# A change to a kernel

A Trainium2 kernel in Tile for eight cores. Each change is traced through the code before it is run; then its result is given, and at the end why.

## The inputs

From the reference program:

~~~python
D_MODEL = 1024
BATCH = 1
SEQ = 512
DEPTH = 1
MEM_LEN = 256
MOBA_HEADS = 8
MOBA_HEAD_DIM = 64
MOBA_BLOCK = 256
MOBA_TOPK = 3
FOX_HEADS = 8
FOX_HEAD_DIM = 64
MEM_HEADS = 4
MEM_HEAD_DIM = 128
Q_BLOCK = 128
ROPE_THETA = 500000.0
ROPE_FRACTION_DIV = 4
N_BRANCHES = 3
D_FF = ((-((-8 * D_MODEL) // 3)) + 255) // 256 * 256
NORM_EPS = 1e-6
MOBA_WIDTH = MOBA_HEADS * MOBA_HEAD_DIM
FOX_WIDTH = FOX_HEADS * FOX_HEAD_DIM
MEM_WIDTH = MEM_HEADS * MEM_HEAD_DIM
IN_SIZES = (MOBA_WIDTH,) * 3 + (FOX_WIDTH,) * 3 + (FOX_HEADS, MEM_WIDTH) + (D_MODEL,) * N_BRANCHES
D_IN = sum(IN_SIZES)
kernel_name = "hybrid_moba_fox_memory_layer"
_drawn_inputs = setup_float32
def setup_float32(seed: int = 0) -> dict:
    key = jax.random.key(0)
    ks = jax.random.split(key, 24)
    L = DEPTH
    def normal(k, shape, scale):
        return jax.random.normal(k, shape, jnp.float32) * scale
    def gain(k, shape):
        return 1.0 + 0.1 * jax.random.normal(k, shape, jnp.float32)
    return {
        "x": normal(ks[0], (BATCH, SEQ, D_MODEL), 1.0),
        "mem": normal(ks[1], (BATCH, MEM_LEN, D_MODEL), 1.0),
        "g_mix": gain(ks[2], (L, D_MODEL)),
        "w_in": normal(ks[3], (L, D_MODEL, D_IN), D_MODEL ** -0.5),
        "b_forget": 4.0 + 0.5 * jax.random.normal(ks[4], (L, FOX_HEADS), jnp.float32),
        "g_q_moba": gain(ks[5], (L, MOBA_HEAD_DIM)),
        "g_k_moba": gain(ks[6], (L, MOBA_HEAD_DIM)),
        "g_q_fox": gain(ks[7], (L, FOX_HEAD_DIM)),
        "g_k_fox": gain(ks[8], (L, FOX_HEAD_DIM)),
        "g_q_mem": gain(ks[9], (L, MEM_HEAD_DIM)),
        "g_k_mem": gain(ks[10], (L, MEM_HEAD_DIM)),
        "g_mem": gain(ks[11], (L, D_MODEL)),
        "w_mem_kv": normal(ks[12], (L, D_MODEL, 2 * MEM_WIDTH), D_MODEL ** -0.5),
        "w_br_moba": normal(ks[13], (L, MOBA_WIDTH, D_MODEL), MOBA_WIDTH ** -0.5),
        "w_br_fox": normal(ks[14], (L, FOX_WIDTH, D_MODEL), FOX_WIDTH ** -0.5),
        "w_br_mem": normal(ks[15], (L, MEM_WIDTH, D_MODEL), MEM_WIDTH ** -0.5),
        "w_out": normal(ks[16], (L, D_MODEL, D_MODEL), D_MODEL ** -0.5),
        "g_ffn": gain(ks[17], (L, D_MODEL)),
        "w_gate": normal(ks[18], (L, D_MODEL, D_FF), D_MODEL ** -0.5),
        "w_up": normal(ks[19], (L, D_MODEL, D_FF), D_MODEL ** -0.5),
        "w_down": normal(ks[20], (L, D_FF, D_MODEL), D_FF ** -0.5),
    }
def setup_float32(seed=0):
    import zlib
    import numpy as np
    out = dict(_drawn_inputs(seed))
    spreads = {}
    factors = {'g_q_moba': 5.983,
     'g_k_moba': 5.891,
     'g_q_fox': 4.584,
     'g_k_fox': 4.977,
     'g_q_mem': 8.0,
     'g_k_mem': 8.0,
     'g_mem': 6.234}
    for name, (base, spread) in spreads.items():
        noise = np.random.default_rng([zlib.crc32(name.encode()), seed]).standard_normal(out[name].shape)
        drawn = base * np.exp(spread * noise) if base else spread * noise
        out[name] = jnp.asarray(drawn.astype(out[name].dtype))
    for name, factor in factors.items():
        out[name] = (out[name] * factor).astype(out[name].dtype)
    return out
def setup_inputs():
    return {k: jnp.asarray(v).astype(jnp.bfloat16) for k, v in setup_float32(0).items()}
~~~

## The kernel

This version passes the check below. Parts that the changes do not touch are left out, as marked.

~~~python
from contextlib import ExitStack
import ml_dtypes
import numpy as np
from concourse import mybir, bass
bf = mybir.dt.bfloat16
f32 = mybir.dt.float32
AF = mybir.ActivationFunctionType
OP = mybir.AluOpType
AX = mybir.AxisListType
G = [list(range(8))]
ALL = ("core_a", "core_b", "hbm")
EPS = 1e-6
def input_shard_spec():
    return {
        "w_br_moba": (None, None, ALL),
        "w_br_fox": (None, None, ALL),
        "w_br_mem": (None, None, ALL),
        "w_out": (None, None, ALL),
        "w_gate": (None, None, ALL),
        "w_up": (None, None, ALL),
        "w_down": (None, ALL, None),
    }
def kernel(tc, ins, outs):
    _body(tc, ins, outs)
def _body(tc, ins, outs):
    nc = tc.nc
    V, S, P, T = nc.vector, nc.scalar, nc.gpsimd, nc.tensor
    x, mem, w = ins["x"], ins["mem"], ins["w_in"]
    out = outs[0]
    S.preload_act_table_set("natural_log_exp_and_others")
    def after(a, *bs):
        for b in bs:
            tc.add_manual_dep(a.ins, b.ins.name, mybir.DependencyInfo(mybir.DependencyClass.NoSync, mybir.DependencyReason.DATA),
# ... lines 34 to 51 left out
    sb = es.enter_context(tc.sbuf_pool(name="sb", bufs=1))
    wk = es.enter_context(tc.sbuf_pool(name="wk", bufs=2))
    w1 = es.enter_context(tc.sbuf_pool(name="w1", bufs=1))
    banks = [es.enter_context(tc.psum_pool(name=f"bank{i}", bufs=1)) for i in range(8)]
    def bank(i, shape, dt=f32):
        return banks[i].tile(shape, dt, name=f"b{i}", tag="b")
    yall = [sb.tile([128, 8, 256], bf, name=f"yall{c}") for c in range(2)]
    ycall = sb.tile([128, 8, 256], bf, name="ycall")
    mall = [sb.tile([128, 8, 128], bf, name=f"ma{c}") for c in range(4)]
# ... lines 61 to 67 stand in the diff
        r = left.pop(0)
        inc = cc.remote_dma_broadcast_einops(dst, src, remote_sem=r, **{kind: pat})
        cc.wait_inc(r, inc, acquire=[dst])
    idt = sb.tile([128, 128], bf, name="idt")
    S.dma_start(out=idt[:], in_=cbd[:, 0:128])
    cbt = sb.tile([128, 4, 128], bf, name="cbt")
# ... lines 74 to 80 stand in the diff
    wmv = sb.tile([128, 8, 128], bf, name="wmv")
    wc = sb.tile([128, 8, 128], bf, name="wc")
    def cols(src, o, n):
# ... lines 84 to 91 stand in the diff
    pid = nc.sync.partition_id()
    pidv = nc.vector.partition_id()
    h2 = pid // 2
    for b in range(2):
        if b == 1:
            nc.sync.dma_start(out=wq[0][:, :, 192:193], in_=cols(w, pid + 3072, 1))
        for j in range(3):
            nc.sync.dma_start(out=wq[1 - b][:, :, j * 64:j * 64 + 64],
                              in_=cols(w, pid * 64 + (b * 3 + j) * 512, 64))
    bfo = sb.tile([128, 1], bf, name="bfo")
    nc.sync.dma_start(out=bfo[:], in_=ins["b_forget"][0:1, bass.ds(pid, 1)].to_broadcast([128, 1]))
    cft = sb.tile([128, 2, 4, 16], f32, name="cft")
    nc.sync.dma_start(out=cft[:].rearrange("p a b c -> p (a b c)"), in_=cfd[:, :])
    grope = sb.tile([128, 2, 16], bf, name="grope")
    nc.sync.dma_start(out=grope[:, 0, :], in_=ins["g_q_moba"][0:1, 0:16].to_broadcast([128, 16]))
# ... lines 107 to 114 stand in the diff
    nc.sync.dma_start(out=gmemb[:, 0, :], in_=ins["g_q_mem"][0:1, :].to_broadcast([128, 128]))
    nc.sync.dma_start(out=gmemb[:, 1, :], in_=ins["g_k_mem"][0:1, :].to_broadcast([128, 128]))
    nc.sync.dma_start(out=wmv[:], in_=cols(ins["w_mem_kv"], h2 * 128 + 512, 128))
    grA = sb.tile([16, 128], bf, name="grA")
    S.dma_start(out=grA[0:8, :], in_=ins["g_mix"][0].rearrange("(k p) -> k p", p=128))
    S.dma_start(out=grA[8:16, :], in_=ins["g_mem"][0].rearrange("(k p) -> k p", p=128))
    grB = sb.tile([10, 128], bf, name="grB")
    P.dma_start(out=grB[0:1, 64:128], in_=ins["g_q_moba"][0:1, :])
    P.dma_start(out=grB[0:1, 0:64], in_=ins["g_q_fox"][0:1, :])
    P.dma_start(out=grB[1:2, 64:128], in_=ins["g_k_moba"][0:1, :])
    P.dma_start(out=grB[1:2, 0:64], in_=ins["g_k_fox"][0:1, :])
    P.dma_start(out=grB[2:10, :], in_=ins["g_ffn"][0].rearrange("(k p) -> k p", p=128))
    wg = sb.tile([128, 8, 384], bf, name="wg")
    for b in range(3):
# ... lines 129 to 145 stand in the diff
    with tc.manual_schedule():
        wz = sb.tile([128, 512], bf, name="wz")
        V.memset(wz[:], 0.0)
        ones = sb.tile([128, 1], bf, name="ones")
        V.memset(ones[:], 1.0)
        sel = sb.tile([33, 128], bf, name="sel")
        V.memset(sel[:], 0.0)
# ... lines 153 to 159 left out
        V.memset(epst[:], EPS)
        one1 = sb.tile([128, 1], f32, name="one1")
        V.memset(one1[:], 1.0)
        def warm(n):
            d = bank(7, [128, 512])
            for _ in range(n):
                T.matmul(d[:], lhsT=wz[:, 0:128], rhs=wz[:], start=True, stop=True)
        own = sb.tile([128, 1], bf, name="own")
        V.tensor_copy(own[:], wz[:, bass.ds(pidv % 2, 1)])
        warm(6)
        gT = sb.tile([128, 26], f32, name="gT")
        gqk = sb.tile([128, 128], f32, name="gqk")
        ropeC = sb.tile([128, 4, 2, 16], f32, name="ropeC")
        ropeS = sb.tile([128, 4, 2, 16], f32, name="ropeS")
        gqc = sb.tile([128, 1], f32, name="gqc")
# ... lines 175 to 181 stand in the diff
        def rstat_eps(i, n):
            V.tensor_scalar(stat[:, i:i + n, 2], stat[:, i:i + n, 0], EPS / 1024, EPS * EPS, OP.mult, OP.add)
        def rstat(i, n, eps=True):
            if eps:
                rstat_eps(i, n)
            S.activation(stat[:, i:i + n, 1], stat[:, i:i + n, 0], AF.Ln, bias=epst[:], scale=1.0 / 1024)
            S.activation(stat[:, i:i + n, 1], stat[:, i:i + n, 1], AF.Exp, scale=-0.5)
        tps = {}
        fillers = []
        def gap():
            if fillers:
                fillers.pop(0)()
        def transp(key, src, b):
            tps[key] = tp = bank(b, [128, 8, 128], bf)
            for k in range(8):
                T.transpose(tp[:, k, :], src[:, k * 128:k * 128 + 128], idb)
# ... lines 198 to 203 left out
        def heads(pj):
            return pj[:, 0:512].rearrange("p (b c) -> p b c", b=2)
        class Pair:
            def __init__(self, p):
                self.p = p
                self.pj = [None, None]
            def proj(self, i, b):
                if self.pj[i] is None:
                    self.pj[i] = bank(2 * self.p + i, [128, 512])
                n = 193 - b
                for k in range(8):
                    T.matmul(self.pj[i][:, 256 * b:256 * b + n], lhsT=xT[:, 2 * self.p + i, k, :], rhs=wq[b][:, k, 0:n],
                             start=(k == 0), stop=(k == 7))
            def norm_sq(self, i):
                if i == 0:
                    self.sq = w1.tile([128, 2, 4, 64], f32, name="sqq")
                S.activation(self.sq[:, i].rearrange("p (b s) d -> p b (s d)", b=2), heads(self.pj[i])[:, :, 0:128], AF.Square)
            def norm_ss(self):
                p, pj = self.p, self.pj
                ps = slice(2 * p, 2 * p + 2)
                ss = wk.tile([128, 2, 4], f32, name="ss")
                V.tensor_reduce(ss[:].rearrange("p t a -> p (t a)"), self.sq[:].rearrange("p t a d -> p (t a) d"), axis=AX.X, op=OP.add)
                gap()
                V.scalar_tensor_tensor(ss[:], ss[:], 1.0 / 64, stat[:, ps, 2].unsqueeze(2).to_broadcast([128, 2, 4]), OP.mult, OP.add)
                self.sc = wk.tile([128, 2, 4], f32, name="sc")
                S.activation(self.sc[:], ss[:], AF.Ln)
                S.activation(self.sc[:], self.sc[:], AF.Exp, scale=-0.5)
            def forget(self, mid=None):
                p, pj = self.p, self.pj
                ps = slice(2 * p, 2 * p + 2)
                self.z = wk.tile([128, 2], f32, name="z")
                self.fa = wk.tile([128, 2], f32, name="fa")
                for i in range(2):
                    V.scalar_tensor_tensor(self.z[:, i:i + 1], pj[i][:, 192:193], stat[:, 2 * p + i, 1:2], bfo[:], OP.mult, OP.add)
                if mid is not None:
                    mid()
                gap()
                V.scalar_tensor_tensor(self.fa[:], self.z[:], -1.0, self.z[:], OP.mult, OP.min)
                S.activation(self.fa[:], self.fa[:], AF.Exp)
                S.activation(self.fa[:], self.fa[:], AF.Ln, bias=one1[:])
            def scale(self):
                p, pj, sc = self.p, self.pj, self.sc
                self.qk = qk = wk.tile([128, 2, 2, 2, 64], bf, name="qk")
                for i in range(2):
                    V.tensor_tensor(qk[:, i].rearrange("p s b d -> p b s d"),
                                    heads(pj[i])[:, :, 0:128].rearrange("p b (s d) -> p b s d", s=2),
                                    sc[:, i].rearrange("p (b s) -> p b s", b=2).unsqueeze(3).to_broadcast([128, 2, 2, 64]), OP.mult)
                ra = w1.tile([128, 2, 2, 2, 16], f32, name="ra")
                xr = qk[:, :, :, 1, 0:16]
                gap()
                V.tensor_tensor(ra[:, 0], xr, ropeC[:, 2 * p:2 * p + 2], OP.mult)
# ... lines 255 to 265 left out
            def vals(self):
                for i in range(2):
                    S.activation(vv[2 * self.p + i][:], heads(self.pj[i])[:, :, 128:192], AF.Copy, scale=stat[:, 2 * self.p + i, 1:2])
            def turn(self, bk, bq):
                p, qk = self.p, self.qk
                tk, tq = bank(bk, [128, 2, 128], bf), bank(bq, [128, 2, 128], bf)
                for s, d in ((1, tk), (0, tq)):
                    for i in range(2):
                        T.transpose(d[:, i, :], qk[:, i, s].rearrange("p b d -> p (b d)"), idb)
                V.tensor_scalar(kT[:, 2 * p:2 * p + 2, :], tk[:], gkc[:], None, OP.mult)
                S.activation(qT[p][:], tq[:], AF.Copy, scale=gqc[:])
# ... lines 277 to 302 left out
        class Attn:
            def __init__(self, t, *bs, pr=None):
                self.t, self.n, self.bs = t, 128 * (t + 1), bs
                self.nm = w1.tile([128, 2], f32, name=f"nm{t}")
                self.rs = w1.tile([128, 2], f32, name=f"rs{t}")
                self.pr = sb.tile([128, 2, 128 * (t + 1)], bf, name=f"pr{t}") if pr is None else pr
                self.s = [None, None]
            def scores(self, part=False):
                t, n = self.t, self.n
                self.s = [bank(b, [128, n])[:] for b in self.bs]
                for h in (1, 0):
                    T.matmul(self.s[h], lhsT=qT[t // 2][h * 64:h * 64 + 64, t % 2, :],
                             rhs=kT[h * 64:h * 64 + 64, 0:t + 1, :].rearrange("p a b -> p (a b)"), start=True, stop=False)
                for h in (1, 0):
                    T.matmul(self.s[h][:, n - 128:n], lhsT=idb, rhs=msk, start=False, stop=(h == 1))
                if not part:
                    self.scores_b()
            def scores_b(self):
                T.matmul(self.s[0], lhsT=sel[:], rhs=cka[:, 0:self.n], start=False, stop=True)
            def top(self, hs=(1, 0)):
                for h in hs:
                    V.tensor_reduce(self.nm[:, h:h + 1], self.s[h], axis=AX.X, op=OP.max, negate=True)
            def exp(self, hs=(1, 0)):
                for h in hs:
                    S.activation(self.pr[:, h, :], self.s[h], AF.Exp, bias=self.nm[:, h:h + 1], accum_out=self.rs[:, h:h + 1])
# ... lines 328 to 330 left out
            def diag(self, E):
                self.dg = sb.tile([128, 2, 128], bf, name=f"dg{self.t}")
                for h in (1, 0):
                    if E is S:
                        S.activation(self.dg[:, h, :], idb, AF.Copy, scale=self.ri[:, h:h + 1])
                    else:
                        V.tensor_scalar(self.dg[:, h, :], idb, self.ri[:, h:h + 1], None, OP.mult)
            def turn(self, *bs):
                t = self.t
                self.pt = [None, None]
                if len(bs) == 1:
                    self.one = bank(bs[0], [128, 2, t + 1, 128])
                    self.pt = [self.one[:, 0], self.one[:, 1]]
                else:
                    self.one = None
                    self.pt = [bank(b, [128, t + 1, 128])[:] for b in bs]
                for h in (1, 0):
                    for j in range(t + 1):
                        T.matmul(self.pt[h][:, j, :], lhsT=self.pr[:, h, j * 128:j * 128 + 128], rhs=self.dg[:, h, :], start=True, stop=True)
            def evac(self, act=True):
                p = sb.tile([128, 2, self.t + 1, 128], bf, name=f"ptb{self.t}")
                self.pts = [p[:, 0], p[:, 1]]
                if self.one is not None:
                    (S.copy if act else V.tensor_copy)(p[:], self.one[:])
                else:
                    q = sb.tile([128, self.t + 1, 128], bf, name=f"pta{self.t}")
                    self.pts[1] = q[:]
                    (S.copy if act else V.tensor_copy)(q[:], self.pt[1])
                    S.copy(p[:, 0], self.pt[0])
            def pv(self, b):
                t = self.t
                self.y = y = bank(b, [128, 128])
                for h in (1, 0):
                    for j in range(t + 1):
                        T.matmul(y[h * 64:h * 64 + 64, :], lhsT=vv[j][:, h, :], rhs=self.pts[h][:, j], start=(j == 0), stop=(j == t))
            def done(self):
# ... lines 367 to 369 left out
                bcast(yall[t // 2][:, :, ts], ymf[t // 2][:, ts], "R p f -> S p R f")
        wkl = sb.tile([128, 8, 128], bf, name="wkl")
        wcl = sb.tile([128, 8, 128], bf, name="wcl")
        wkh = sb.tile([128, 8, 128], bf, name="wkh")
        wch = sb.tile([128, 8, 128], bf, name="wch")
        xhT = sb.tile([128, 2, 8, 128], bf, name="xhT")
        ftmp = [sb.tile([128, 8, 128], f32, name=f"ftmp{i}") for i in range(2)]
        def fold1(src, go, tmp):
            P.tensor_tensor(tmp[:], src[:], gT[:, go:go + 8].unsqueeze(2).to_broadcast([128, 8, 128]), OP.mult)
        def fold2(tmp, hi, lo):
# ... lines 380 to 453 stand in the diff
                V.reciprocal(ri[:], self.rs[:])
                gap()
                self.dg = w1.tile([128, 2, 128], bf, name="dgm")
                for t in range(2):
                    V.tensor_scalar(self.dg[:, t, :], idb, ri[:, t:t + 1], None, OP.mult)
            def pturn(self, b):
                self.pt = pt = bank(b, [128, 2, 256])
                for t in range(2):
                    for j in range(2):
                        T.matmul(pt[:, j, t * 128:t * 128 + 128], lhsT=self.pr[:, t, j * 128:j * 128 + 128], rhs=self.dg[:, t, :],
                                 start=True, stop=True)
            def pevac(self):
                self.pts = w1.tile([128, 2, 256], bf, name="ptsm")
                V.tensor_copy(self.pts[:], self.pt[:])
# ... lines 468 to 474 stand in the diff
        gas = {}
        def rows_r(b):
            rbp = bank(b, [128, 512])
            for t in range(4):
                T.matmul(rbp[:, t * 128:t * 128 + 128], lhsT=rb[:, t:t + 1].to_broadcast([128, 128]), rhs=idb, start=True, stop=True)
            return lambda: S.copy(rbc[:], rbp[:])
# ... lines 481 to 486 stand in the diff
            for _ in range(n):
                if pefill:
                    pefill.pop(0)()
        def gate(b, c, bk):
            def mm(k):
                if k == 0:
                    gas[b, c] = bk[:, b % 2] if b < 2 else bk[:]
                if k == 7:
                    complete.add((b, c))
                T.matmul(gas[b, c], lhsT=wg[:, k, b * 128:b * 128 + 128], rhs=xT[:, 2 * c:2 * c + 2, k, :], start=(k == 0), stop=(k == 7))
            pefill.extend([lambda k=k: mm(k) for k in range(8)])
        def gate_mul(b, c):
            while (b, c) not in complete:
                pgap()
            gs = w1.tile([128, 256], bf, name=f"gs{b}{c}")
            V.tensor_tensor(gs[:], gas[b, c], rbc[:, 256 * c:256 * c + 256], OP.mult)
            gas[b, c] = gs
        def gate_act(b, c):
            S.activation(th[c][:, b, :], gas[b, c][:], AF.Tanh, scale=0.5)
        mms, zs, zcs = {}, {}, {}
        def branch(c, b0, b1):
            z = [bank(b0, [128, 256]), bank(b1, [128, 256])]
            for r in range(8):
                for h in range(2):
                    T.matmul(z[h][:], lhsT=wbr[h * 64:h * 64 + 64, r, :], rhs=yall[c][h * 64:h * 64 + 64, r, :],
                             start=(r == 0), stop=(r == 7))
            zs[c] = z
        def branch_mul(c):
            z = zs[c]
            mm = [wk.tile([128, 256], bf, name=f"mm{b}") for b in range(3)]
            V.scalar_tensor_tensor(mm[0][:], th[c][:, 0, :], 1.0, z[1][:], OP.add, OP.mult)
            V.scalar_tensor_tensor(mm[1][:], th[c][:, 1, :], 1.0, z[0][:], OP.add, OP.mult)
            V.tensor_tensor(mm[2][:], mm[0][:], mm[1][:], OP.add)
# ... lines 520 to 522 left out
        st = [dict() for _ in range(4)]
        r2 = [sb.tile([128, 1], f32, name=f"r2{rt}") for rt in range(4)]
        x2o = [sb.tile([128, 128], bf, name=f"x2o{c}") for c in range(4)]
        def merge(c, b):
            zc = bank(b, [128, 2, 128])
            for t in range(2):
                for r in range(4):
                    T.matmul(zc[:, t, :], lhsT=wbc[:, r, :], rhs=ycall[:, 2 * r + c, t * 128:t * 128 + 128], start=(r == 0), stop=(r == 3))
                zcs[2 * c + t] = zc[:, t, :]
        def merge_mul(rt):
            c, t = rt // 2, rt % 2
            m2 = wk.tile([128, 128], bf, name="m2")
            V.scalar_tensor_tensor(m2[:], th[c][:, 2, t * 128:t * 128 + 128], 1.0, zcs[rt], OP.add, OP.mult)
            mg = sb.tile([128, 128], bf, name=f"mg{rt}")
            V.tensor_tensor(mg[:], m2[:], mms[c][:, t * 128:t * 128 + 128], OP.add)
            bcast(mall[rt][:], mg[:], "R p f -> S p R f")
        def proj_out(rt, b):
            xp = bank(b, [128, 128])
            for r in range(8):
                T.matmul(xp[:], lhsT=wo[:, r, :], rhs=mall[rt][:, r, :], start=(r == 0), stop=(r == 7))
            V.scalar_tensor_tensor(x2o[rt][:], xp[:], 0.5, xoT[:, rt, :], OP.mult, OP.add)
            bcast(x2all[rt][:], x2o[rt][:], "R p f -> S p R f")
        def sq2(rt):
            st[rt]["sq"] = sq = wk.tile([128, 8, 128], bf, name="sq2")
            V.tensor_tensor(sq[:], x2all[rt][:], x2all[rt][:], OP.mult)
        def sums(rt, b):
            sq = st[rt]["sq"]
            ssp = bank(b, [128, 1])
            for k in range(8):
                T.matmul(ssp[:], lhsT=sq[:, k, :], rhs=ones[:], start=(k == 0), stop=(k == 7))
            rr = r2[rt][:]
            V.tensor_scalar(rr, ssp[:], 1.0 / 1024, EPS, OP.mult, OP.add)
            P.tensor_tensor(rr, rr, halfp[:], OP.pow)
        def up(rt, i, b, mid=None):
            st[rt][i] = gu = bank(b, [128, 352])
            for k in range(8):
                if k == 6 and mid is not None:
# ... lines 560 to 567 left out
        def turn(rt, b):
            act = st[rt]["act"]
            ta = bank(b, [128, 3, 128], bf)
            for i, (o, n) in enumerate(FF):
                T.transpose(ta[0:n, i, :], act[:, o:o + n], idb)
            st[rt]["aT"] = aT = wk.tile([128, 3, 128], bf, name="aT")
            S.copy(aT[:, 0:2, :], ta[:, 0:2, :])
            S.copy(aT[0:96, 2, :], ta[0:96, 2, :])
# ... lines 576 to 615 left out
        def fin_own(rt, b):
            fo = bank(b, [128, 128])
            T.matmul(fo[:], lhsT=x2o[rt][:], rhs=idb, start=True, stop=True)
            S.copy(ftmp[rt][:, 7], fo[:])
        def fin_v(rt):
            d = drs[rt]
            work = ftmp[rt]
            fo_s, t4, t2, t1 = work[:, 7], work[:, 0:4], work[:, 4:6], work[:, 6]
            V.tensor_tensor(t4, d[:, 0:4], d[:, 4:8], OP.add)
            V.tensor_tensor(t2, t4[:, 0:2], t4[:, 2:4], OP.add)
            V.tensor_tensor(t1, t2[:, 0], fo_s, OP.add)
            fs = wk.tile([128, 128], bf, name=f"fs{rt}")
            V.tensor_tensor(fs[:], t1, t2[:, 1], OP.add)
            bcast(fas[rt][:], fs[:], "R p f -> S p R f")
            nc.sync.dma_start(out=out[0, rt * 128:rt * 128 + 128, :], in_=fas[rt][:].rearrange("p a b -> p (a b)"))
        def fin(rt, b):
            fo = bank(b, [128, 128])
            T.matmul(fo[:], lhsT=x2o[rt][:], rhs=idb, start=True, stop=False)
            for r in range(8):
                T.matmul(fo[:], lhsT=idb, rhs=drs[rt][:, r, :], start=False, stop=(r == 7))
            fs = wk.tile([128, 128], bf, name="fs")
            V.tensor_copy(fs[:], fo[:])
            bcast(fas[rt][:], fs[:], "R p f -> S p R f")
            nc.sync.dma_start(out=out[0, rt * 128:rt * 128 + 128, :], in_=fas[rt][:].rearrange("p a b -> p (a b)"))
        transp("x0", xs[0], 4)
        stats(0, xs[0][:])
        gps = bank(6, [128, 16], bf)
        T.transpose(gps[:], grA[:], idb[0:16, 0:16])
        transp("x1", xs[1], 5)
        transp("x2", xs[2], 3)
        V.tensor_copy(xT[:, 0], tps["x0"][:])
        V.tensor_copy(gT[:, 0:16], gps[:])
        stats(1, xs[1][:])
        S.copy(xT[:, 1], tps["x1"][:])
        S.copy(xT[:, 2], tps["x2"][:])
        rstat(0, 2)
        stats(2, xs[2][:])
        warm(7)
        gX = [sb.tile([128, 8, 128], bf, name=f"gX{i}") for i in range(2)]
        for i in range(2):
            P.tensor_copy(gX[i][:], gT[:, 8 * i:8 * i + 8].unsqueeze(2).to_broadcast([128, 8, 128]))
        pa, pb = Pair(0), Pair(1)
        def fold_wq(b, c0, c1, ks=slice(0, 8)):
            n = ks.stop - ks.start
            V.tensor_tensor(wq[b][:, ks, c0:c1], wq[b][:, ks, c0:c1],
                            gT[:, ks].unsqueeze(2).to_broadcast([128, n, c1 - c0]), OP.mult)
# ... lines 662 to 665 left out
        pa.proj(0, 1)
        pa.proj(1, 1)
        pb.proj(0, 1)
        fold_wq(0, 192, 193)
        for j in range(3):
            V.tensor_tensor(wq[0][:, :, j * 64:j * 64 + 64], wq[0][:, :, j * 64:j * 64 + 64], gX[0][:, :, 0:64], OP.mult)
        pa.proj(0, 0)
        pa.norm_sq(0)
        pa.proj(1, 0)
        gps2 = bank(7, [128, 10], bf)
        T.transpose(gps2[:], grB[:], idb[0:10, 0:10])
        pa.norm_sq(1)
        for i in range(2):
            for tab, k in ((ropeC, 0), (ropeS, 1)):
                V.tensor_tensor(tab[:, :, i, :], cft[:, k, :, :], grope[:, i, :].unsqueeze(1).to_broadcast([128, 4, 16]), OP.mult)
        fold1(wmk, 8, ftmp[0])
        V.tensor_tensor(wkh[:], wmk[:], gX[1][:], OP.mult)
        pb.proj(0, 0)
        stats(3, xs[3][:])
        pa.norm_ss()
        V.tensor_copy(gT[:, 16:26], gps2[:])
        V.tensor_scalar(gqc[:], gT[:, 16:17], 0.125, None, OP.mult)
        V.tensor_copy(gkc[:], gT[:, 17:18])
        V.memset(gqc[64:80, :], 0.125)
# ... lines 690 to 779 stand in the diff
        a1.top((1,))
        m.top(0)
        a1.top((0,))
        m.neg(0)
        m.top(1)
        a1.exp((1,))
        a0.turn(0)
        a0.evac()
        m.exp(0)
        m.neg(1)
# ... lines 790 to 804 stand in the diff
        m.pturn(1)
        gate(2, 0, bank(0, [128, 256]))
        pgap(3)
        a2.exp((1,))
        gate_mul(0, 0)
        a1.pv(3)
        a1.done()
        m.pevac()
        a3.scores()
        pgap(1)
        m.out(1)
# ... lines 816 to 823 stand in the diff
        gate_mul(2, 0)
        a2.inv()
        a2.diag(V)
        for b in range(3):
            gate_act(b, 0)
        a3.exp((1,))
        branch(0, 3, 4)
        branch_mul(0)
        a3.top((0,))
        a3.exp((0,))
        a2.turn(5, 1)
        a2.evac()
# ... lines 836 to 841 stand in the diff
        pgap(11)
        a2.pv(3)
        a3.inv()
        a3.diag(V)
        a2.done()
        V.tensor_copy(xoT[:], xT[:, :, bass.ds(pidv, 1), :].rearrange("p t o c -> p t (o c)"))
        a3.turn(2, 6)
        a3.evac()
        pgap(5)
# ... lines 851 to 858 left out
        gate(2, 1, bank(1, [128, 256]))
        pgap(8)
# ... lines 861 to 881 left out
        turn(0, 1)
# ... lines 883 to 888 left out
        turn(1, 1)
# ... lines 890 to 897 left out
        up(3, 0, 2, mid=lambda: turn(2, 1))
# ... lines 899 to 902 left out
        down(2, 3, 0, mid=lambda: turn(3, 5))
# ... lines 904 to 907 left out
~~~

## The check

Each version is built for the chip and then run in the instruction-level simulator with its race detector on. The run must end, and the outputs must be finite and agree with the reference within bounds. A version can fail by a data race, a semaphore race, a deadlock, NaN or inf, wrong values, a read of memory that it has not written, or a refusal by the build. The simulator fills memory that was never written with NaN and refuses most reads of bytes that still belong to an earlier tile. Tile gives a tile its slot at its first write; tiles of one tag take their slots in the order in which the code first writes them, while other ready work may be reordered; a deadlock over slots is found when the kernel is built.

## Change 1, to the kernel above

~~~diff
--- before.py
+++ after.py
@@ -61,7 +61,8 @@
     x2all = [sb.tile([128, 8, 128], bf, name=f"xa{c}") for c in range(4)]
     drs = [sb.tile([128, 8, 128], bf, name=f"dr{rt}") for rt in range(4)]
     fas = [sb.tile([128, 8, 128], bf, name=f"fa{rt}") for rt in range(4)]
-    every = [*yall, *yall, drs[3], fas[3], ycall, *mall, *x2all, *drs, *fas]
+    kvall = sb.tile([128, 8, 384], bf, name="kvall")
+    every = [kvall, *yall, *yall, drs[3], fas[3], ycall, *mall, *x2all, *drs, *fas]
     cc = es.enter_context(tc.collective(replica_groups=G, shared_outs=[e[:] for e in every], sems=len(every)))
     left = list(cc.sems)
     def bcast(dst, src, pat, kind="repeat"):
@@ -74,7 +75,7 @@
     idb, tri, triones, msk, id2 = idt[:], cbt[:, 0, :], cbt[:, 0:2, :], cbt[:, 2, :], cbt[:, 3, :]
     m1 = cbt[:, 1, :]
     xs = [sb.tile([128, 1024], bf, name=f"xs{t}") for t in range(4)]
-    ms = [sb.tile([128, 1024], bf, name=f"ms{t}") for t in range(2)]
+    ms = sb.tile([128, 1024], bf, name="ms")
     wq = [sb.tile([128, 8, 194 - 2 * b], bf, name=f"wq{b}") for b in range(2)]
     V.memset(wq[0][:, :, 193:194], 0.0)
     wmk = sb.tile([128, 8, 128], bf, name="wmk")
@@ -84,8 +85,6 @@
         return src[0, :, bass.ds(o, n)].rearrange("(k p) c -> p k c", p=128)
     def load_x(t):
         nc.sync.dma_start(out=xs[t][:], in_=x[0, 128 * t:128 * t + 128, :])
-    def load_m(t):
-        nc.sync.dma_start(out=ms[t][:], in_=mem[0, 128 * t:128 * t + 128, :])
     load_x(0)
     load_x(1)
     load_x(2)
@@ -107,8 +106,7 @@
     nc.sync.dma_start(out=grope[:, 1, :], in_=ins["g_k_moba"][0:1, 0:16].to_broadcast([128, 16]))
     nc.sync.dma_start(out=wmk[:], in_=cols(ins["w_mem_kv"], h2 * 128, 128))
     load_x(3)
-    load_m(0)
-    load_m(1)
+    nc.sync.dma_start(out=ms[:], in_=mem[0, bass.ds((pid % 2) * 128, 128), :])
     nc.sync.dma_start(out=wc[:], in_=cols(w, h2 * 128 + 3080, 128))
     nc.sync.dma_start(out=cbt[:].rearrange("p a b -> p (a b)"), in_=cbd[:, 128:640])
     gmemb = sb.tile([128, 2, 128], bf, name="gmemb")
@@ -129,17 +127,19 @@
         nc.sync.dma_start(out=wg[:, :, b * 128:b * 128 + 128],
                           in_=w[0, :, bass.ds(pid * 128 + 3592 + 1024 * b, 128)].rearrange("(k p) c -> p k c", p=128))
     wbr = sb.tile([128, 8, 128], bf, name="wbr")
-    nc.sync.dma_start(out=wbr[64:128], in_=ins["w_br_moba"][0].rearrange("(r d) c -> d r c", d=64))
-    nc.sync.dma_start(out=wbr[0:64], in_=ins["w_br_fox"][0].rearrange("(r d) c -> d r c", d=64))
     wbc = sb.tile([128, 4, 128], bf, name="wbc")
-    nc.sync.dma_start(out=wbc[:], in_=ins["w_br_mem"][0].rearrange("(r d) c -> d r c", d=128))
     xoT = sb.tile([128, 4, 128], bf, name="xoT")
     wo = sb.tile([128, 8, 128], bf, name="wo")
-    nc.sync.dma_start(out=wo[:], in_=ins["w_out"][0].rearrange("(r d) c -> d r c", d=128))
     wgu = sb.tile([128, 2, 8, 352], bf, name="wgu")
-    nc.sync.dma_start(out=wgu[:, 0], in_=ins["w_gate"][0].rearrange("(k p) c -> p k c", p=128))
-    nc.sync.dma_start(out=wgu[:, 1], in_=ins["w_up"][0].rearrange("(k p) c -> p k c", p=128))
     wdn = sb.tile([128, 3, 1024], bf, name="wdn")
+    def load_late():
+        nc.sync.dma_start(out=wgu[:, 0], in_=ins["w_gate"][0].rearrange("(k p) c -> p k c", p=128))
+        nc.sync.dma_start(out=wbr[64:128], in_=ins["w_br_moba"][0].rearrange("(r d) c -> d r c", d=64))
+        nc.sync.dma_start(out=wbr[0:64], in_=ins["w_br_fox"][0].rearrange("(r d) c -> d r c", d=64))
+        nc.sync.dma_start(out=wbc[:], in_=ins["w_br_mem"][0].rearrange("(r d) c -> d r c", d=128))
+        nc.sync.dma_start(out=wo[:], in_=ins["w_out"][0].rearrange("(r d) c -> d r c", d=128))
+    def load_up():
+        nc.sync.dma_start(out=wgu[:, 1], in_=ins["w_up"][0].rearrange("(k p) c -> p k c", p=128))
     def load_wdn():
         nc.sync.dma_start(out=wdn[:, 0:2, :], in_=ins["w_down"][0, 0:256, :].rearrange("(k p) c -> p k c", p=128))
         nc.sync.dma_start(out=wdn[0:96, 2, :], in_=ins["w_down"][0, 256:352, :])
@@ -175,7 +175,7 @@
         gkc = sb.tile([128, 1], f32, name="gkc")
         stat = sb.tile([128, 8, 3], f32, name="stat")
         xT = sb.tile([128, 4, 8, 128], bf, name="xT")
-        mT = sb.tile([128, 2, 8, 128], bf, name="mT")
+        mT = sb.tile([128, 1, 8, 128], bf, name="mT")
         def stats(i, src):
             sq = w1.tile([128, 1024], bf, name="sqj")
             S.activation(sq[:], src, AF.Square, accum_out=stat[:, i, 0:1])
@@ -380,74 +380,91 @@
             for ks in (slice(0, 4), slice(4, 8)):
                 P.tensor_tensor(lo[:, ks], tmp[:, ks], hi[:, ks], OP.subtract)
         hv = pidv % 2
-        mv = sb.tile([128, 2, 128], bf, name="mv")
+        kv = sb.tile([128, 384], bf, name="kv")
+        kown = sb.tile([128, 2, 384], bf, name="kown")
         yc = sb.tile([128, 256], bf, name="yc")
         class Mem:
             def __init__(self):
-                self.pj, self.hi, self.lo, self.ss, self.sc, self.th, self.tl, self.t2, self.tt = [[None, None] for _ in range(9)]
-                for g in range(2):
-                    self.hi[g], self.lo[g] = [sb.tile([128, 2, 128], bf, name=f"hl{n}{g}") for n in "ab"]
+                self.pj = [None, None]
+                self.kl = sb.tile([128, 2, 128], bf, name="kl")
+                self.hi, self.lo = [sb.tile([128, 2, 128], bf, name=f"hl{n}") for n in "ab"]
             def proj(self, g, b, i, lo, ks=range(8)):
                 if self.pj[g] is None:
-                    self.pj[g] = bank(b, [128, 2, 128])
+                    self.pj[g] = bank(b, [128, 1 + g, 128])
                 src, hl = ((mT, (wkh, wkl)), (xhT, (wch, wcl)))[g]
                 for k in ks:
                     T.matmul(self.pj[g][:, i, :], lhsT=src[:, i, k, :], rhs=hl[lo][:, k, :], start=(k == 0 and not lo), stop=(k == 7 and lo == 1))
-            def projv(self, b, i):
-                if i == 0:
-                    self.pvv = bank(b, [128, 2, 128])
+            def projv(self, b):
+                self.pvv = bank(b, [128, 128])
                 for k in range(8):
-                    T.matmul(self.pvv[:, i, :], lhsT=mT[:, i, k, :], rhs=wmv[:, k, :], start=(k == 0), stop=(k == 7))
+                    T.matmul(self.pvv[:], lhsT=mT[:, 0, k, :], rhs=wmv[:, k, :], start=(k == 0), stop=(k == 7))
             def vals(self):
-                for i in range(2):
-                    S.activation(mv[:, i], self.pvv[:, i], AF.Copy, scale=stat[:, 4 + i, 1:2])
-            def norm_sq(self, g):
-                if g == 0:
-                    self.sq = w1.tile([128, 2, 2, 128], f32, name="sqm")
-                S.activation(self.sq[:, g], self.pj[g][:], AF.Square)
+                S.activation(kv[:, 256:384], self.pvv[:], AF.Copy, scale=self.ksc[:, 1:2])
+            def knorm_sq(self):
+                self.ksq = w1.tile([128, 128], f32, name="ksq")
+                self.kss = w1.tile([128, 2], f32, name="kss")
+                S.activation(self.ksq[:], self.pj[0][:, 0], AF.Square, accum_out=self.kss[:, 0:1])
+            def knorm_eps(self):
+                rstat_eps(4, 1)
+                V.tensor_scalar(self.kss[:, 1:2], stat[:, 4, 0:1], 1.0 / 1024, EPS, OP.mult, OP.add)
+            def knorm(self):
+                V.scalar_tensor_tensor(self.kss[:, 0:1], self.kss[:, 0:1], 1.0 / 128, stat[:, 4, 2:3], OP.mult, OP.add)
+                self.ksc = w1.tile([128, 2], f32, name="ksc")
+                S.activation(self.ksc[:], self.kss[:], AF.Ln)
+                S.activation(self.ksc[:], self.ksc[:], AF.Exp, scale=-0.5)
+            def kfin(self):
+                kf = self.ksq
+                V.scalar_tensor_tensor(self.kl[:, 0], self.pj[0][:, 0], self.ksc[:, 0:1], gqk[:], OP.mult, OP.mult)
+                V.scalar_tensor_tensor(kf[:], self.pj[0][:, 0], self.ksc[:, 0:1], gqk[:], OP.mult, OP.mult)
+                gap()
+                V.tensor_tensor(self.kl[:, 1], kf[:], self.kl[:, 0], OP.subtract)
+            def kturn(self, b):
+                self.ktt = bank(b, [128, 2, 128], bf)
+                for j in range(2):
+                    T.transpose(self.ktt[:, j], self.kl[:, j], idb)
+            def kevac(self):
+                V.tensor_copy(kv[:, 0:256].rearrange("p (a b) -> p a b", a=2), self.ktt[:])
+                bcast(kvall[:], kv[:], "R p f -> S p R f")
+            def kget(self):
+                V.tensor_copy(kown[:], kvall[:, bass.ds((pidv // 2) * 2, 2), :])
+            def norm_sq(self):
+                self.sq = w1.tile([128, 2, 128], f32, name="sqm")
+                S.activation(self.sq[:], self.pj[1][:], AF.Square)
             def norm_ss(self):
-                ss = wk.tile([128, 4], f32, name="ssm")
-                V.tensor_reduce(ss[:], self.sq[:].rearrange("p g i d -> p (g i) d"), axis=AX.X, op=OP.add)
-                V.scalar_tensor_tensor(ss[:], ss[:], 1.0 / 128, stat[:, 4:8, 2], OP.mult, OP.add)
-                sc = wk.tile([128, 4], f32, name="scm")
-                S.activation(sc[:], ss[:], AF.Ln)
-                S.activation(sc[:], sc[:], AF.Exp, scale=-0.5)
-                self.sc = [sc[:, 0:2], sc[:, 2:4]]
-            def kfin(self):
-                kf = w1.tile([128, 2, 128], f32, name="kf")
-                for i in range(2):
-                    V.scalar_tensor_tensor(kf[:, i], self.pj[0][:, i], self.sc[0][:, i:i + 1], gqk[:], OP.mult, OP.mult)
-                self.pj[0] = kf
-            def high(self, g):
-                S.copy(self.hi[g][:], self.pj[g][:])
-            def low(self, g):
-                V.tensor_tensor(self.lo[g][:], self.pj[g][:], self.hi[g][:], OP.subtract)
-            def turn(self, g, b, mid=None):
-                self.tt[g] = bank(b, [128, 2, 2, 128], bf)
-                for j, s_ in enumerate((self.hi[g], self.lo[g])):
-                    if j and mid is not None:
-                        mid()
+                ss = wk.tile([128, 2], f32, name="ssm")
+                V.tensor_reduce(ss[:], self.sq[:], axis=AX.X, op=OP.add)
+                gap()
+                V.scalar_tensor_tensor(ss[:], ss[:], 1.0 / 128, stat[:, 5:7, 2], OP.mult, OP.add)
+                self.sc = w1.tile([128, 2], f32, name="scm")
+                S.activation(self.sc[:], ss[:], AF.Ln)
+                S.activation(self.sc[:], self.sc[:], AF.Exp, scale=-0.5)
+            def high(self):
+                S.copy(self.hi[:], self.pj[1][:])
+            def low(self):
+                V.tensor_tensor(self.lo[:], self.pj[1][:], self.hi[:], OP.subtract)
+            def turn(self, b):
+                self.tt = bank(b, [128, 2, 2, 128], bf)
+                for j, s_ in enumerate((self.hi, self.lo)):
                     for i in range(2):
-                        T.transpose(self.tt[g][:, j, i, :], s_[:, i, :], idb)
-            def evac(self, g):
-                t2 = sb.tile([128, 2, 2, 128], bf, name=f"hlt{g}")
-                V.tensor_copy(t2[:], self.tt[g][:])
-                self.th[g], self.tl[g] = t2[:, 0], t2[:, 1]
+                        T.transpose(self.tt[:, j, i, :], s_[:, i, :], idb)
+            def evac(self):
+                t2 = sb.tile([128, 2, 2, 128], bf, name="hlt")
+                V.tensor_copy(t2[:], self.tt[:])
+                self.qh, self.ql = t2[:, 0], t2[:, 1]
             def scores(self, b, t):
                 if t == 0:
                     self.s = [None, None]
                     self.mx, self.nm, self.rs = [w1.tile([128, 2], f32, name=f"{n}m") for n in ("mx", "nm", "rs")]
                     self.pr = w1.tile([128, 2, 256], bf, name="prm")
                 self.s[t] = s = bank(b, [128, 256])
-                (kh, qh), (kl, ql) = self.th, self.tl
-                for n, (q, k) in enumerate(((qh, kh), (qh, kl), (ql, kh))):
-                    T.matmul(s[:], lhsT=q[:, t, :], rhs=k.rearrange("p a b -> p (a b)"), start=(n == 0), stop=(n == 2))
+                for n, (q, k) in enumerate(((self.qh, 0), (self.qh, 1), (self.ql, 0))):
+                    T.matmul(s[:], lhsT=q[:, t, :], rhs=kown[:, :, k * 128:k * 128 + 128], start=(n == 0), stop=(n == 2))
             def top(self, t):
                 V.tensor_reduce(self.mx[:, t:t + 1], self.s[t][:], axis=AX.X, op=OP.max)
             def neg(self, t):
-                V.scalar_tensor_tensor(self.nm[:, t:t + 1], self.mx[:, t:t + 1], -1.0, self.sc[1][:, t:t + 1], OP.mult, OP.mult)
+                V.scalar_tensor_tensor(self.nm[:, t:t + 1], self.mx[:, t:t + 1], -1.0, self.sc[:, t:t + 1], OP.mult, OP.mult)
             def exp(self, t):
-                S.activation(self.pr[:, t], self.s[t][:], AF.Exp, bias=self.nm[:, t:t + 1], scale=self.sc[1][:, t:t + 1],
+                S.activation(self.pr[:, t], self.s[t][:], AF.Exp, bias=self.nm[:, t:t + 1], scale=self.sc[:, t:t + 1],
                              accum_out=self.rs[:, t:t + 1])
             def diag(self):
                 ri = wk.tile([128, 2], f32, name="ri")
@@ -468,7 +485,7 @@
             def out(self, b):
                 self.y = y = bank(b, [128, 256])
                 for j in range(2):
-                    T.matmul(y[:], lhsT=mv[:, j], rhs=self.pts[:, j, :], start=(j == 0), stop=(j == 1))
+                    T.matmul(y[:], lhsT=kown[:, j, 256:384], rhs=self.pts[:, j, :], start=(j == 0), stop=(j == 1))
         rb = sb.tile([128, 4], bf, name="rb")
         rbc = sb.tile([128, 512], f32, name="rbc")
         th = [sb.tile([128, 3, 256], bf, name=f"th{c}") for c in range(2)]
@@ -481,6 +498,10 @@
         def fold_wg(b):
             P.tensor_tensor(wg[:, :, b * 128:b * 128 + 128], wg[:, :, b * 128:b * 128 + 128],
                             gT[:, 0:8].unsqueeze(2).to_broadcast([128, 8, 128]), OP.mult)
+        def fold_wgu(i):
+            for k in (0, 4):
+                P.tensor_tensor(wgu[:, i, k:k + 4, :], wgu[:, i, k:k + 4, :],
+                                gT[:, 18 + k:22 + k].unsqueeze(2).to_broadcast([128, 4, 352]), OP.mult)
         pefill = []
         complete = set()
         def pgap(n=1):
@@ -690,90 +711,85 @@
         V.memset(gkc[64:80, :], 1.0)
         transp("x3", xs[3], 5)
         V.tensor_copy(xT[:, 3], tps["x3"][:])
-        transp("m0", ms[0], 6)
-        transp("m1", ms[1], 4)
-        S.copy(mT[:, 0], tps["m0"][:])
-        fillers += [lambda: V.tensor_copy(mT[:, 1], tps["m1"][:])]
+        transp("m", ms, 6)
+        fillers += [lambda: V.tensor_copy(mT[:, 0], tps["m"][:])]
         fillers += [lambda: V.tensor_tensor(wch[:], wc[:], gX[0][:], OP.mult)]
         pa.scale()
         fold2(ftmp[0], wkh, wkl)
+        stats(4, ms[:])
         pa.vals()
         rstat(2, 2)
         pb.norm_sq(0)
         pb.proj(1, 1)
         pb.proj(1, 0)
         pb.norm_sq(1)
-        stats(4, ms[0][:])
         pa.forget()
+        V.tensor_tensor(wmv[:], wmv[:], gX[1][:], OP.mult)
         pb.norm_ss()
-        for i in range(2):
-            V.tensor_copy(xhT[:, i:i + 1], xT[:, bass.ds(hv * 2 + i, 1)])
         m = Mem()
         m.proj(0, 5, 0, 0)
         m.proj(0, 5, 0, 1)
+        m.knorm_sq()
+        m.knorm_eps()
         pa.turn(4, 6)
-        m.proj(0, 5, 1, 0)
-        m.proj(0, 5, 1, 1)
+        m.knorm()
+        V.tensor_scalar(gqk[:], gmemb[:, 0, :], 128 ** -0.5, None, OP.mult)
+        V.tensor_tensor(gqk[:], gqk[:], gmemb[:, 1, :], OP.mult)
+        for i in range(2):
+            V.tensor_copy(xhT[:, i:i + 1], xT[:, bass.ds(hv * 2 + i, 1)])
+        m.projv(0)
+        fillers += [lambda: V.tensor_copy(rb[:], stat[:, 0:4, 1])]
+        m.kfin()
+        m.vals()
         pa.lf()
         fold1(wc, 0, ftmp[1])
         fold2(ftmp[1], wch, wcl)
-        fold_wg(0)
-        fold_wg(1)
-        fold1(wmv, 8, wmv)
-        fold_wg(2)
-        for i in range(2):
-            for k in (0, 4):
-                P.tensor_tensor(wgu[:, i, k:k + 4, :], wgu[:, i, k:k + 4, :],
-                                gT[:, 18 + k:22 + k].unsqueeze(2).to_broadcast([128, 4, 352]), OP.mult)
+        for b in range(3):
+            fold_wg(b)
         m.proj(1, 1, 0, 0)
+        m.kturn(5)
+        m.kevac()
+        V.memset(wgu[0:1, 0, 0, 0:1], 0.0)
+        load_late()
+        fold_wgu(0)
         m.proj(1, 1, 0, 1, range(0, 4))
         pa.cums(7)
         m.proj(1, 1, 0, 1, range(4, 8))
         m.proj(1, 1, 1, 0)
-        V.tensor_copy(rb[:], stat[:, 0:4, 1])
         S_rbc = rows_r(4)
-        stats(5, ms[1][:])
         pa.cums_hi()
         a0, a1, a2, a3 = Attn(0, 4, 0), Attn(1, 3, 6), Attn(2, 4, 5), Attn(3, 6, 2, pr=gX[1][:].rearrange("p (h a) b -> p h (a b)", h=2))
         pb.scale()
         pa.cums_lo()
-        m.norm_sq(0)
         S_rbc()
         m.proj(1, 1, 1, 1)
-        V.scalar_tensor_tensor(gqk[:], gmemb[:, 0, :], 128 ** -0.5, gmemb[:, 1, :], OP.mult, OP.mult)
-        m.norm_sq(1)
+        m.norm_sq()
         pb.turn(6, 7)
         pb.forget(pb.vals)
         a0.scores()
-        m.high(1)
-        rstat_eps(4, 2)
-        V.tensor_copy(stat[:, 6:8, 2], stat[:, bass.ds(hv * 2, 2), 2])
+        m.high()
+        V.tensor_copy(stat[:, 5:7, 2], stat[:, bass.ds(hv * 2, 2), 2])
         m.norm_ss()
         pb.lf()
-        m.low(1)
+        m.low()
         g01 = bank(7, [128, 2, 256])
         gate(0, 0, g01)
         gate(1, 0, g01)
         pgap(10)
         pgap(2)
-        m.turn(1, 6)
+        m.turn(6)
         pb.cums(2)
         pgap(1)
-        m.kfin()
-        m.high(0)
         a0.top()
-        m.low(0)
-        m.evac(1)
-        m.turn(0, 5, lambda: pgap(2))
-        pgap(1)
+        m.evac()
+        pgap(3)
         a0.exp()
         a1.scores(True)
         pb.cums_hi()
         a0.inv()
-        m.evac(0)
+        m.kget()
         pb.cums_lo()
         a0.diag(S)
-        rstat(4, 2, False)
         m.scores(1, 0)
         a1.scores_b()
         m.scores(2, 1)
@@ -790,15 +806,12 @@
         a1.exp((0,))
         m.exp(1)
         a2.scores()
-        m.projv(0, 0)
-        m.projv(0, 1)
         a2.top((1,))
         a1.inv()
         a1.diag(V)
         a0.pv(3)
         m.diag()
         a1.turn(6)
-        m.vals()
         a1.evac()
         a0.done()
         a2.top((0,))
@@ -816,8 +829,9 @@
         a3.top((1,))
         V.tensor_copy(yc[:], m.y[:])
         bcast(ycall[:], yc[:], "R p f -> S p R f")
-        V.memset(wdn[0:1, 0, 0:1], 0.0)
-        load_wdn()
+        V.memset(wgu[0:1, 1, 0, 0:1], 0.0)
+        load_up()
+        fold_wgu(1)
         a2.exp((0,))
         pre = S.preload_act_table_set("exp_and_others")
         gate_mul(1, 0)
@@ -836,6 +850,8 @@
         merge(0, 0)
         merge_mul(0)
         merge_mul(1)
+        V.memset(wdn[0:1, 0, 0:1], 0.0)
+        load_wdn()
         g11 = bank(7, [128, 2, 256])
         gate(0, 1, g11)
         gate(1, 1, g11)
~~~

### Trace

1. Hunks in order.
- `kvall` [128,8,384] bf joins `every`; `sems=len(every)` goes from 23 to 24.
- `ms` becomes one tile; `load_m` becomes one DMA of rows `(pid % 2) * 128`.
- The late weight loads become `load_late` and `load_up`.
- `mT` shrinks to one block.
- `Mem` is rewritten: `kv`, `kown`, `kl`, a K path (`knorm_sq` to `kget`) and a Q path with a single group. `out` reads `kown`.
- `fold_wgu(i)` is new.
- The main sequence: bank 6 for "m", bank 5 for K and `ktt`, bank 0 for `pvv`; `rb` becomes a filler; `stat` rows 5:7; `wmv` is folded on V.
- `projv` and `vals` leave the late part; the `wdn` memset and load move later; `load_up` and `fold_wgu(1)` take their old place.

2. Exchange indices. Does each core get its own head's two halves? Core 5 loads memory rows 128 to 255 (5%2=1) and head `h2`=2 columns of `w_mem_kv`; core 4 loads rows 0 to 127 for the same head. `bcast(kvall[:], kv[:], "R p f -> S p R f")` puts rank r in `kvall[:, r]`. Core 5 copies `bass.ds((pidv // 2) * 2, 2)` = ranks 4 and 5. Cores 0 and 1 take 0:2, cores 6 and 7 take 6:8, the end of the tile. On the DMA the largest start is 128, so rows end at 256 of 256. Memory order 0, 1 is rank order; indices close.

3. Semaphores of the exchange. `left.pop(0)` takes one per call. The new call is one and the list grows by one, so the margin is unchanged. Is a semaphore bound to the list position of its tile? The old list began `*yall, *yall, drs[3]` while calls run in program order and pass `dst` separately, so the pop carries no such binding. `cc.wait_inc(r, inc, acquire=[dst])` names `kvall`, and the only reader is `kget` on V. `kvall` and `kv` are each written once, so no peer's write meets a reuse.

4. Contents of `kv` at the send. Columns 0:256 come from `kevac`, columns 256:384 from `m.vals()`, which stands earlier in the main sequence than `m.kevac()`. All 384 columns are written. `ktt[:, j]` holds [d, memory] for hi (j=0) and lo (j=1); `kown[:, :, k * 128:k * 128 + 128]` gives 2×128 columns, memory order. The three products are qh·kh, qh·kl, ql·kh, as before. A 3-D rhs into [128,256] has the form of `gate`'s `xT[:, 2 * c:2 * c + 2, k, :]`; both have 256 columns. For `out`, `kown[:, j, 256:384]` has memory rows on partitions, matching `pts[:, j, :]`.

5. Norm arithmetic. `stats(4, ms[:])` writes `stat[:,4,0]` before `knorm_eps`. That writes `stat[:,4,2]` = ms·EPS + EPS² through `rstat_eps(4, 1)`, and `kss[:,1]` = ms + EPS. `knorm` turns `kss[:,0]` into mean raw² + EPS(ms+EPS), which is the head norm of an unscaled row. Ln then Exp at -0.5 over both columns gives `ksc[:,0]` for K and `ksc[:,1]`, the row's own rstd, for V. The dropped `rstat(4, 2, False)` fed only the old `vals`, now served by `ksc[:,1:2]`. On Q, `stat[:, 5:7, 2]` receives rows hv*2 and hv*2+1, and `norm_ss` reads 5:7. `rstat(0, 2)` and `rstat(2, 2)` wrote those rows earlier. Source rows 0:4 and destination 5:7 do not overlap.

6. `kf = self.ksq`: is the square still needed? Only its `accum_out` is used, in `kss`, so overwriting is harmless and is ordered by the tile's accesses. `kl[:,0]` is rounded to bf16, and `kl[:,1]` is the f32 value less it. `gqk` is built by two V instructions before `m.kfin()`; its inputs `gmemb` are loaded before the block. Each V instruction has at most one PSUM input, as the Trainium skill's PSUM page requires.

7. Fillers. Does `mT` exist before `m.proj(0, 5, 0, 0)`? The list gets the `mT` copy and then `wch`. Printed gaps: one in `pa.scale`, one in `pa.forget`, one in `pb.norm_ss`, all before `m = Mem()`. Both are consumed. `rb` is appended before `m.kfin()`, whose `gap()` emits it; `rows_r(4)` follows. `stat[:, 0:4, 1]` was completed by `rstat(2, 2)`. Part of `scale` is left out; more gaps there would only drain sooner.

8. Banks.
- Bank 5: x3 (evacuated), `pj[0]`, `ktt`, then a2. The last readers of `pj[0]` are the two V instructions in `kfin`, before `kturn`; `kevac` reads `ktt` before `a2.scores`.
- Bank 0: `pa.pj[0]`, `pvv`, `a0.s[1]`, later gate. `pa.scale`, `pa.vals` and `pa.forget` are ahead of `m.projv(0)`; the bodies of `lf` and `cums` are left out, though `forget` copies into `z` and `fa`. `m.vals()` precedes `a0.scores()`.
- Bank 6: m, `pa.turn`, `pb.turn`, `m.turn(6)`, a1. `m.evac()` stands before `a1.scores(True)`.
- Bank 1: `pj[1]` ends with `m.low()`, before `m.scores(1, 0)`.
The K group on bank 5 starts once at k=0 of the hi pass and stops at the lo pass; no second start falls between them.

9. Gate counts: 10+2+1+3 = 16 matmuls before `m.scores`, for two gates of 8. Previously 10+2+1+2+1 = 16. Equal.

10. Queue cycles. V's `kevac` waits for `kturn`, behind `m.proj(1, 1, 0, 0)` on PE; that needs `wch` and `xhT`, both earlier on V. `projv` needs `wmv`, folded on V before `pb.norm_ss`. S's `vals` waits for `projv` and `knorm`, all earlier. P: `fold_wgu(0)` waits for the DMA, which waits for the V memset after `kevac`. The PE work before that needs from P `wkl`, which P makes sooner; `wcl` and `fold_wg` are also ahead of `fold_wgu(0)` in P's order. `fold_wgu(1)` waits for `load_up`, which waits for the memset after the `yc` copy on V, needing nothing later on P. No cycle appears across cores either: every core sends before `kget`.

11. Late loads. The memset of one element of `wgu[:, 0]`, the DMA over all of it and the fold are ordered by tile accesses. `wbr`, `wbc` and `wo` are loaded before `branch`, `merge` and `proj_out` appear. `wgu[:, 1]` is loaded and folded at the `ycall` send, before any printed `up`. `wdn` is loaded before `down`. Does V's `wmv` fold with bf16 `gX[1]` lose precision? The gain is a bf16 input passed through a transpose, so `gX[1]` holds it exactly. The reuse of `gX[1]` as a3's `pr` comes at `a3.exp`, much later.

12. Space per partition: +6144 +768 +1536 +512 +512 for the new tiles, against -2048 -2048 -512 -1024 -1024 -1024 -1024 for the smaller or removed ones. That is +768 bytes plus small statistics tiles; growth is small. Names: `load_m`, `mv`, `th`/`tl` of `Mem` and the old `norm_sq(g)` have no remaining printed use.

13. Weighing: no step left a fault open. The riskiest new access is `kget`'s dynamic read of `kvall`, closed by `cc.wait_inc(r, inc, acquire=[dst])` in `bcast` and by `m.vals()` standing before `m.kevac()`. The remaining doubt is in the left-out bodies of `lf`, `cums` and the collective. The forecast is that the version will pass.

Verdict before the run: it passes the check (chance of passing: 86 in 100).

### Result

The version passed the check.

## Why change 1 passed

A near version read memory that it had not written, or went out of bounds:

~~~text
concourse.bass_interp.WorkerFailure: Worker process crashed during simulation: 1 (exit code 1), 2 (exit code 1), 3 (exit code 1), 4 (exit code 1), 5 (exit code 1), 6 (exit code 1), 7 (exit code 1), 8 (exit code 1)
Worker 1 raised RuntimeError: Attempt to read data for sbuf tensor wgu_214 (id: 49) accessed memory that's uninitialized
(The other workers' errors are in this exception's `raised`, and on stderr.)
~~~

From that version to this one:

~~~diff
--- before.py
+++ after.py
@@ -499,4 +499,8 @@
             P.tensor_tensor(wg[:, :, b * 128:b * 128 + 128], wg[:, :, b * 128:b * 128 + 128],
                             gT[:, 0:8].unsqueeze(2).to_broadcast([128, 8, 128]), OP.mult)
+        def fold_wgu(i):
+            for k in (0, 4):
+                P.tensor_tensor(wgu[:, i, k:k + 4, :], wgu[:, i, k:k + 4, :],
+                                gT[:, 18 + k:22 + k].unsqueeze(2).to_broadcast([128, 4, 352]), OP.mult)
         pefill = []
         complete = set()
@@ -743,8 +747,4 @@
         for b in range(3):
             fold_wg(b)
-        for i in range(2):
-            for k in (0, 4):
-                P.tensor_tensor(wgu[:, i, k:k + 4, :], wgu[:, i, k:k + 4, :],
-                                gT[:, 18 + k:22 + k].unsqueeze(2).to_broadcast([128, 4, 352]), OP.mult)
         m.proj(1, 1, 0, 0)
         m.kturn(5)
@@ -752,4 +752,5 @@
         V.memset(wgu[0:1, 0, 0, 0:1], 0.0)
         load_late()
+        fold_wgu(0)
         m.proj(1, 1, 0, 1, range(0, 4))
         pa.cums(7)
@@ -831,4 +832,5 @@
         V.memset(wgu[0:1, 1, 0, 0:1], 0.0)
         load_up()
+        fold_wgu(1)
         a2.exp((0,))
         pre = S.preload_act_table_set("exp_and_others")
~~~

The likeliest break lay in moving the `w_gate` and `w_up` loads behind an in-place fold. In the kernel before the change both DMAs into `wgu` stood ahead of the scheduled block, so any later fold read loaded bytes. Here they sit in `load_late()` and `load_up()`, called far down the sequence.

Tile derives dependencies from accesses in the order in which the code issues them, so a fold written above its load does not wait for it. `fold_wgu(0)` stands directly after `load_late()` and `fold_wgu(1)` directly after `load_up()`, so each Pool read of `wgu[:, i, k:k + 4, :]` depends on the DMA that filled it.

The near version kept `for i in range(2):` with its folds right after `fold_wg(b)`, above both loads and both `V.memset` lines. Its message, a read of `wgu_214` that is "uninitialized", fits that Pool `tensor_tensor`, likely at `i = 0`. Had the read been allowed, the later DMAs would have put unfolded weights over the result (not run). The deciding rule comes from the code's order and the message.

On a chip. No chip run of this version is shown, and a pass in the simulator leaves that open.

The trace in hindsight. The forecast was right. Step 11 decided it: the memset, the DMA and the fold of `wgu[:, 0]` are ordered by tile accesses, and `wgu[:, 1]` is loaded and then folded. The recounts hold: 23 to 24 entries, 16 gate matmuls on both sides, 9472 bytes added against 8704 freed, net +768. Step 13 called `kget` the riskiest access; the near run points to `wgu` instead. The pass settles, for the simulator, the doubts over `lf`, `cums`, the collective and the cross-core order. Steps 7 and 8 leaned in part on left-out bodies, and say so.

To carry over. When a weight load is moved later in a Tile kernel, find every in-place fold or other reader of that buffer and check that each is still issued after the load that fills its slice.
